# A change to a kernel

A Trainium2 kernel in Tile. Each change is traced through the code before it is run; then its result is given, and at the end why.

## The inputs

From the reference program:

~~~python
D_MODEL = 1024
BATCH = 1
SEQ = 1024
DEPTH = 2
DEC_BATCH = 8
DEC_SEQ = 8
PAST_LEN = 512
PAGE_SIZE = 128
N_META = 16
N_A_LAYERS = DEPTH // 2
N_B_LAYERS = DEPTH - N_A_LAYERS
H_A = 8
DK_A = D_MODEL // (2 * H_A)
DV_A = D_MODEL // H_A
CHUNK_A = 64
GATE_CAP = 15.0
H_B = 16
DH_B = D_MODEL // H_B
Q_BLOCK = 128
D_FF = -(-8 * D_MODEL // (3 * 256)) * 256
EPS = 1e-6
kernel_name = 'fox_mlstm_yoco_step'
_drawn_inputs = setup_inputs
def setup_inputs(seed: int = 0) -> dict:
    key = jax.random.key(seed)
    ks = jax.random.split(key, 32)
    f32 = jnp.float32
    n_pages = PAST_LEN // PAGE_SIZE
    n_phys = (DEC_BATCH * n_pages * 5) // 4
    HK, HV, HD = H_A * DK_A, H_A * DV_A, H_B * DH_B
    def nrm(k, shape, scale=1.0):
        return jax.random.normal(k, shape, f32) * scale
    def gain(k, shape):
        return 1.0 + 0.05 * jax.random.normal(k, shape, f32)
    page_table = jax.random.permutation(ks[8], n_phys)[:DEC_BATCH * n_pages].reshape(DEC_BATCH, n_pages).astype(jnp.int32)
    return {
        'x_prompt': nrm(ks[0], (BATCH, SEQ, D_MODEL)),
        'x_sample': nrm(ks[1], (DEC_BATCH, DEC_SEQ, D_MODEL)),
        'state_C': nrm(ks[2], (N_A_LAYERS, DEC_BATCH, H_A, DK_A, DV_A), 0.5),
        'state_n': nrm(ks[3], (N_A_LAYERS, DEC_BATCH, H_A, DK_A), 0.5),
        'state_m': nrm(ks[4], (N_A_LAYERS, DEC_BATCH, H_A)),
        'cache_k': nrm(ks[5], (n_phys, PAGE_SIZE, H_B, DH_B)),
        'cache_v': nrm(ks[6], (n_phys, PAGE_SIZE, H_B, DH_B)),
        'cache_logf': jax.nn.log_sigmoid(3.0 + nrm(ks[7], (n_phys, PAGE_SIZE, H_B))),
        'page_table': page_table,
        'meta_tokens': nrm(ks[9], (N_META, D_MODEL)),
        'norm_a': gain(ks[10], (N_A_LAYERS, D_MODEL)),
        'w_in_a': nrm(ks[11], (N_A_LAYERS, D_MODEL, 2 * HK + 2 * HV + 2 * H_A), D_MODEL ** -0.5),
        'b_ig_a': nrm(ks[12], (N_A_LAYERS, H_A), 0.5),
        'b_fg_a': 3.0 + nrm(ks[13], (N_A_LAYERS, H_A), 0.5),
        'mh_norm_a': gain(ks[14], (N_A_LAYERS, H_A, DV_A)),
        'w_out_a': nrm(ks[15], (N_A_LAYERS, HV, D_MODEL), HV ** -0.5),
        'norm_kv': gain(ks[16], (D_MODEL,)),
        'w_kvf': nrm(ks[17], (D_MODEL, 2 * HD + H_B), D_MODEL ** -0.5),
        'b_fg_b': 3.0 + nrm(ks[18], (H_B,), 0.5),
        'k_norm_b': gain(ks[19], (DH_B,)),
        'norm_b': gain(ks[20], (N_B_LAYERS, D_MODEL)),
        'w_qo_b': nrm(ks[21], (N_B_LAYERS, D_MODEL, HD + D_MODEL), D_MODEL ** -0.5),
        'q_norm_b': gain(ks[22], (N_B_LAYERS, DH_B)),
        'w_out_b': nrm(ks[23], (N_B_LAYERS, HD, D_MODEL), HD ** -0.5),
        'norm_ffn': gain(ks[24], (DEPTH, D_MODEL)),
        'w_gate_up': nrm(ks[25], (DEPTH, D_MODEL, 2 * D_FF), D_MODEL ** -0.5),
        'w_down': nrm(ks[26], (DEPTH, D_FF, D_MODEL), D_FF ** -0.5),
        'norm_final': gain(ks[27], (D_MODEL,)),
    }
def setup_inputs(seed=0):
    import zlib
    import numpy as np
    out = dict(_drawn_inputs(seed))
    spreads = {}
    factors = {'cache_logf': 2.945, 'norm_b': 8.0, 'q_norm_b': 8.0}
    for name, (base, spread) in spreads.items():
        noise = np.random.default_rng([zlib.crc32(name.encode()), seed]).standard_normal(out[name].shape)
        drawn = base * np.exp(spread * noise) if base else spread * noise
        out[name] = __import__('jax').numpy.asarray(drawn.astype(out[name].dtype))
    for name, factor in factors.items():
        out[name] = (out[name] * factor).astype(out[name].dtype)
    return out
~~~

## The kernel

This version passes the check below. Parts that the changes do not touch are left out, as marked.

~~~python
from contextlib import ExitStack
import concourse.bass as bass
import concourse.tile as tile
from concourse import mybir
from concourse.masks import make_identity
F32 = mybir.dt.float32
F32R = mybir.dt.float32r
I32 = mybir.dt.int32
AF = mybir.ActivationFunctionType
ALU = mybir.AluOpType
AX = mybir.AxisListType
PSUM = bass.MemoryType.PSUM
DRAM = bass.MemoryType.DRAM
P = 128
D = 1024
KT = D // P
NB, NQ = 8, 8
NS = NB * NQ
NM = 16
SEQ = 1024
T0 = NS + NM
T = T0 + SEQ
NP = NM + SEQ
TT = [(0, T0)] + [(T0 + P * i, T0 + P * (i + 1)) for i in range(SEQ // P)]
NT = len(TT)
GRP = [(0, 1, 2), (3, 4, 5), (6, 7, 8)]
TS = [(TT[g[0]][0], TT[g[-1]][1]) for g in GRP]
SL = max(b - a for a, b in TS)
HA, DK, DV = 8, 64, 128
HB, DH = 16, 64
DFF = 2816
NF = DFF // P
PAGE, NPG = 128, 4
PAST = PAGE * NPG
EPS = 1e-6
CAP = 15.0
# ... lines 37 to 42 stand in the diff
        self.n = 0
    def pool(self, name, bufs=1, **kw):
        if kw.get("space") is not DRAM:
            kw.setdefault("reuse_waits", "tile")
        return self.tc.tile_pool(name=name, bufs=bufs, **kw)
    def uid(self, s):
        self.n += 1
        return f"{s}_{self.n}"
    def mm3(self, ps, sh, sl, mh, ml, first, last):
        mm = self.nc.tensor.matmul
        mm(ps, sh, mh, start=first, stop=False)
        mm(ps, sh, ml, start=False, stop=False)
        mm(ps, sl, mh, start=False, stop=last)
    def consts(self):
        nc, I = self.nc, self.I
        c = self.ctx.enter_context(self.pool("const"))
        self.dram = self.ctx.enter_context(self.tc.tile_pool(name="scr", bufs=1, space=DRAM))
# ... lines 60 to 62 left out
        self.ones = c.tile([P, P], F32, name="ones")
        nc.vector.memset(self.ones, 1.0)
        self.eps = c.tile([P, 1], F32, name="eps")
        nc.vector.memset(self.eps, EPS)
        self.gain = c.tile([P, NG], F32, name="gain")
# ... lines 68 to 70 left out
        with self.pool("g0") as gp, self.pool("g0p", space=PSUM) as pp:
            rows = gp.tile([NG, P], F32, name="grows")
            for at, src, n in (
                (G_A, I["norm_a"][0], 8), (G_F, I["norm_ffn"].rearrange("l d -> (l d)"), 16),
                (G_KV, I["norm_kv"], 8), (G_B, I["norm_b"][0], 8), (G_FIN, I["norm_final"], 8),
                (G_MH, I["mh_norm_a"][0].rearrange("h d -> (h d)"), 8),
            ):
                nc.scalar.dma_start(rows[at : at + n, :], src.rearrange("(k p) -> k p", p=P))
            ps = pp.tile([P, NG], F32, name="gps")
            nc.tensor.transpose(ps, rows, self.ident[:NG, :NG])
            nc.vector.tensor_copy(self.gain, ps)
    def wpools(self, ctx, raw, split, **side):
        self.wp = ctx.enter_context(self.pool(self.uid("wpool"), **(side or {"side": "right"})))
        self.wbufs = (raw, split)
    def load_w(self, pieces, g=None, nk=KT, keep=None):
        nc = self.nc
        n = sum(p.shape[1] for p in pieces)
        new = lambda pool, nm, dt, bufs: pool.tile([P, max(nk * n, self.wmin)], dt, name=self.uid(nm), tag=nm, bufs=bufs)[
            :, : nk * n].rearrange("p (k n) -> p k n", k=nk)
        if self.slots:
            x = self.slot
            cut = lambda t: t[:, : nk * n].rearrange("p (k n) -> p k n", k=nk)
            raw = cut(self.slots[x % 2])
            self.slot += 1
        else:
            raw = new(self.wp, "wraw", F32, self.wbufs[0])
        if self.slots and not keep:
            hi, lo = (cut(self.slots[y]) for y in (2 + x % 4, 6 + x % 4))
        else:
            pool, bufs = (keep, 1) if keep else (self.wp, self.wbufs[1])
            hi, lo = (new(pool, nm, F32R, bufs) for nm in ("whi", "wlo"))
        o = 0
        for p in pieces:
            w = p.shape[1]
            nc.sync.dma_start(raw[:, :, o : o + w], p.rearrange("(k p) n -> p k n", p=P))
            o += w
        if g is None:
            self.split(raw, hi, lo)
        else:
            for k in range(nk):
                gk = self.gain[:, g + k : g + k + 1]
                nc.scalar.activation(hi[:, k], raw[:, k], AF.Copy, scale=gk)
                nc.vector.scalar_tensor_tensor(out=lo[:, k], in0=raw[:, k], scalar=gk, in1=hi[:, k].bitcast(F32),
                                               op0=ALU.mult, op1=ALU.subtract)
        return hi, lo
    def split(self, src, hi, lo):
        self.nc.scalar.copy(hi, src)
        self.nc.vector.tensor_tensor(out=lo, in0=src, in1=hi.bitcast(F32), op=ALU.subtract)
    def log_sigmoid(self, pool, x, shape, tag):
# ... lines 120 to 126 left out
        nc.vector.tensor_tensor(out=z, in0=z, in1=e, op=ALU.mult)
        nc.vector.tensor_tensor(out=q, in0=z, in1=z, op=ALU.mult)
        nc.vector.tensor_scalar(out=w, in0=q, scalar1=2.0 / 17, scalar2=2.0 / 15, op0=ALU.mult, op1=ALU.add)
        for k in (13, 11, 9, 7, 5, 3, 1):
            nc.vector.tensor_tensor(out=w, in0=w, in1=q, op=ALU.mult)
            nc.vector.tensor_scalar(out=w, in0=w, scalar1=2.0 / k, scalar2=None, op0=ALU.add)
        nc.vector.tensor_tensor(out=w, in0=w, in1=z, op=ALU.mult)
        nc.vector.scalar_tensor_tensor(out=x, in0=x, scalar=0.0, in1=w, op0=ALU.min, op1=ALU.subtract)
    def new_x(self, t):
        n = TS[t][1] - TS[t][0]
        self.X[t] = tuple(
            self.xp.tile([P, KT, n], F32R, name=self.uid(f"x{t}{s}"), tag=f"x{t}{s}") for s in "hl"
        )
        return self.X[t]
    def x_tile(self, i, k):
        t = i // 3
        o = TS[t][0]
        a, b = TT[i][0] - o, TT[i][1] - o
        xh, xl = self.X[t]
        return xh[:, k, a:b], xl[:, k, a:b]
    def fm_cols(self, ps, wh, wl, t):
        xh, xl = self.X[t]
        for k in range(KT):
            self.mm3(ps, wh[:, k, :], wl[:, k, :], xh[:, k, :], xl[:, k, :], k == 0, k == KT - 1)
    def tm_proj(self, pieces, g, pp, tag, bufs, evac, then=None):
        n = sum(p.shape[1] for p in pieces)
        halves = [
            self.load_w([p[z * 512 : (z + 1) * 512] for p in pieces], None if g is None else g + 4 * z, nk=4)
            for z in range(2)
        ]
        for i, (t0, t1) in enumerate(TT):
            m = t1 - t0
            ps = pp.tile([P, 512], F32, name=self.uid("tmps"), tag=tag, bufs=bufs)
            for k in range(KT):
                wh, wl = halves[k // 4]
                xh, xl = self.x_tile(i, k)
                self.mm3(ps[:m, :n], xh, xl, wh[:, k % 4, :], wl[:, k % 4, :], k == 0, k == KT - 1)
            evac(i, m, ps)
            if then and i % 3 == 2:
                then(i // 3)
    def add_sq(self, H, t, m, sp, x):
        nc = self.nc
        t0, t1 = TS[t]
        n = t1 - t0
        if x == 0:
            self.sums[t] = sp.tile([P, SL], F32, name=self.uid("ns"), tag="ns", bufs=2)
            nc.scalar.activation(self.sums[t][:, :n], H[t][:, m], AF.Square)
            return
        sq = sp.tile([P, SL], F32, name=self.uid("nq"), tag="nq", bufs=2)[:, :n]
# ... lines 176 to 182 stand in the diff
        ps = pp.tile([P, 512], F32, name=self.uid("nps"), tag="n")
        nc.tensor.matmul(ps[:, :n], self.ones, self.sums[t][:, :n], start=True, stop=True)
        r = sp.tile([P, SL], F32, name=self.uid("nr"), tag="nr")[:, :n]
        nc.scalar.activation(r, ps[:, :n], AF.Sqrt, scale=1.0 / D, bias=self.eps)
        for i in GRP[t]:
            yield
            rs = r[:, TT[i][0] - t0 : TT[i][1] - t0]
            nc.vector.reciprocal(rs, rs)
# ... lines 191 to 197 stand in the diff
                for k in range(2):
                    nc.vector.scalar_tensor_tensor(
                        out=y[:, k], in0=H[t][:, 2 * z + k], scalar=self.gain[:, g + 2 * z + k : g + 2 * z + k + 1],
                        in1=r, op0=ALU.mult, op1=ALU.mult)
# ... lines 202 to 207 stand in the diff
        self.hD = self.dram.tile([P, KT, T], F32, name="hD")
        self.X = {}
        self.wmin = 0
        self.slots = None
        cy, cb = ExitStack(), ExitStack()
        with ExitStack() as c1:
            self.xp = c1.enter_context(self.pool("x"))
            with ExitStack() as c2:
                vp = c2.enter_context(self.pool("vH"))
                vt = [vp.tile([P, 3 * HA * (DV + 1)], F32, name=f"vA{t}") for t in range(3)]
                heads = self.phase_a(vt)
                H = [v[:, : KT * (t1 - t0)].rearrange("p (k n) -> p k n", k=KT) for v, (t0, t1) in zip(vt, TS)]
                self.mlp(H, I["w_out_a"][0], 0, heads, cb)
            ys = cy.enter_context(self.pool("yS")).tile([P, KT, T0], F32, name="yS")
            self.phase_b(ys, cy.enter_context(self.pool("wg7")), cb)
            self.attend_prompt(ys)
            cy.close()
            hp = c1.enter_context(self.pool("H"))
            H = [hp.tile([P, KT, t1 - t0], F32, name=f"Ht{t}") for t, (t0, t1) in enumerate(TS)]
            self.mlp(H, I["w_out_b"][0], 1)
    def mlp(self, H, w, l, heads=None, cb=None):
        nc = self.nc
# ... lines 230 to 235 stand in the diff
            wp = cw.enter_context(self.pool(self.uid("slots"), side="right"))
            self.slot = 0
            slots = {x: wp.tile([P, max(self.wmin, KT * P)], F32 if x < 2 else F32R, name=self.uid("slot"))
                     for x in (range(10) if cb else (*range(2, 10), 0, 1))}
            with ExitStack() as c:
                gp = c.enter_context(self.pool(self.uid("gh")))
                wp = c.enter_context(self.pool(self.uid("wo")))
                pp = c.enter_context(self.pool(self.uid("po"), bufs=3, space=PSUM))
                load = lambda e, t: e.dma_start(H[t], self.hD[:, :, TS[t][0] : TS[t][1]])
                ws = []
                for m in range(KT):
                    cut = lambda a: a[:, : KT * P].rearrange("p (k n) -> p k n", k=KT)
                    if cb:
                        raw = wp.tile([P, KT, P], F32, name=self.uid("woraw"), tag="raw", bufs=1) if m < 4 else cut(slots[m % 2])
                    else:
                        raw = cut(slots[1 - m % 2])
                    nc.sync.dma_start(raw, w[:, m * P : (m + 1) * P].rearrange("(k p) n -> p k n", p=P))
                    if (m < 4) == bool(cb):
                        both = wp.tile([P, 2, KT, P], F32R, name=self.uid("wo2"), tag="both", bufs=4)
                        ws.append((both[:, 0], both[:, 1]))
                    else:
                        ws.append((cut(slots[2 + m % 4]), cut(slots[6 + m % 4])))
                    self.split(raw, *ws[m])
                    t = m // 3
                    if m in (1, 4, 7) and (t == 0 or not heads):
                        load(nc.gpsimd if heads else nc.sync, t)
                def unit(t, m, x):
                    n = TS[t][1] - TS[t][0]
                    ps = pp.tile([P, 512], F32, name=self.uid("pops"), tag="po")
# ... lines 265 to 271 stand in the diff
                    for x in range(3):
                        unit(0, x, x)
                        for _ in range(2):
                            gate(1)
                    while gate(1):
                        pass
                    load(nc.gpsimd, 1)
                    H2 = [2]
                    for t, m in ((0, 3), (1, 0), (1, 1), (0, 4), (1, 2), (0, 5), (1, 3), (0, 6), (1, 4), (0, 7), (1, 5),
                                 (1, 6), (1, 7)):
                        unit(t, m, m)
                        if not gate(2) and H2:
                            load(nc.gpsimd, H2.pop())
                    run = (x for t in range(2) for x in norm(t))
                else:
                    for m in range(KT):
                        unit(0, m, m)
                    run = norm(0)
                    for m in range(KT):
                        unit(1, m, m)
                        next(run, None)
# ... lines 293 to 318 stand in the diff
        return f
    return deco
@_add(Net)
def load_x(self):
    nc, I = self.nc, self.I
    with self.pool("lx", bufs=2) as lp, self.pool("lxp", bufs=2, space=PSUM) as pp:
        gr = lp.tile([P, D], F32, name="gr", bufs=1)
        nc.scalar.dma_start(gr, I["norm_a"][0].partition_broadcast(P))
        for i, (t0, t1) in enumerate(TT):
            n = t1 - t0
            if i % 3 == 0:
                self.new_x(i // 3)
            xin = lp.tile([P, D], F32, name="xin", bufs=3)
# ... lines 332 to 336 left out
            xn = lp.tile([P, D], F32, name="xn")
            r = lp.tile([P, 2], F32, name="r0")
            nc.scalar.activation(xn[:n], xin[:n], AF.Square, accum_out=r[:n, 0:1])
            nc.scalar.activation(r[:n, 1:2], r[:n, 0:1], AF.Sqrt, scale=1.0 / D, bias=self.eps[:n])
            nc.vector.reciprocal(r[:n, 1:2], r[:n, 1:2])
            nc.vector.scalar_tensor_tensor(out=xn[:n], in0=xin[:n], scalar=r[:n, 1:2], in1=gr[:n], op0=ALU.mult,
                                           op1=ALU.mult)
            hs = lp.tile([P, KT, P], F32, name="hs")
            for g in range(2):
                ks = slice(4 * g, 4 * g + 4)
# ... lines 347 to 350 left out
                o = t0 - TS[i // 3][0]
                xh, xl = self.X[i // 3]
                self.split(ps[:, :, :n], xh[:, ks, o : o + n], xl[:, ks, o : o + n])
# ... lines 354 to 357 left out
                (nc.scalar.copy if g else nc.vector.tensor_copy)(hs[:, ks, :n], ps[:, :, :n])
            nc.gpsimd.dma_start(self.hD[:, :, t0:t1], hs[:, :, :n])
@_add(Net)
def phase_a(self, vt):
    nc, I, O = self.nc, self.I, self.O
    w_in = I["w_in_a"][0]
    qkD = self.dram.tile([8, P, T], F32, name="qkD")
    ogD = self.dram.tile([8, P, T], F32, name="ogD")
    v = lambda i: vt[i // 3][:, i % 3 * HA * (DV + 1) : (i % 3 + 1) * HA * (DV + 1)].rearrange(
        "p (h d) -> p h d", h=HA)
    with ExitStack() as c3:
# ... lines 369 to 373 left out
        self.fin = (tm, den, ssq)
# ... lines 375 to 381 left out
        with ExitStack() as cw, self.pool("ppA0", bufs=4, space=PSUM) as pp:
            self.wpools(cw, 3, 4)
            self.load_x()
            for c in (3, 0, 1, 2):
                c0 = 2 * HA * DK + 256 * c
# ... lines 387 to 392 left out
        pp = c3.enter_context(self.pool("ppA", bufs=2, space=PSUM))
        self.wpools(c3, 2, 3, side="left")
        self.cache_prep()
        def qk_out():
            for m in range(8):
                wh, wl = self.load_w([w_in[:, m * P : (m + 1) * P]])
# ... lines 399 to 413 left out
        def gates_out():
            get = lambda m: self.load_w([w_in[:, (16 + m) * P : (17 + m) * P]])
            ws = [get(0)]
            for m in range(8):
                wh, wl = ws[m]
                for t, (t0, t1) in enumerate(TS):
                    n = t1 - t0
                    ps = pp.tile([P, 512], F32, name=self.uid("mmA"), tag="mmA")
                    xh, xl = self.X[t]
# ... lines 423 to 432 left out
        def heads(gp, pp, tag="gh", op=None):
# ... lines 434 to 454 left out
    nc, I = self.nc, self.I
# ... lines 456 to 468 left out
        on = sp.tile([P, PAST], F32, name="cso")
        ps = pp.tile([P, 512], F32, name="csps")
        for n in range(NPG):
            nc.tensor.transpose(ps[:, n * P : n * P + P], lp[:, n].rearrange("p b h -> p (b h)"), self.ident)
        nc.scalar.activation(lt, ps, AF.Copy, scale=-1.0)
# ... lines 474 to 480 left out
    nc, I, O = self.nc, self.I, self.O
    tm, den, ssq = self.fin
    if True:
        bias = kp.tile([P, 16], F32, name="gbias")
# ... lines 485 to 593 left out
    nc, I, O = self.nc, self.I, self.O
# ... lines 595 to 597 left out
        for _ in range(n):
# ... lines 599 to 606 left out
        load = lambda i: self.chunk_load(i, sets[i % 3], *args)
# ... lines 608 to 663 left out
    ps = pp.tile([P, P], F32, name="nnp", tag="cps")
# ... lines 665 to 671 left out
def chunk_load(self, i, rp, pp, kp, C, v, qkD, eD, wD, tm, eb=None):
    nc = self.nc
    t0, t1 = TT[i]
# ... lines 675 to 685 left out
    return dict(qk=qk, eb=eb, qw=qw, kw=kw)
@_add(Net)
def first_load(self, R, sp):
    nc, I = self.nc, self.I
# ... lines 690 to 703 left out
    ps = pp.tile([P, 512], F32, name="n0p", tag="sps")
# ... lines 705 to 753 left out
        ps = pp.tile([P, 2, DV + 1], F32, name=f"cp{i}{z}", tag="cps")
# ... lines 755 to 766 left out
def chunk_out(self, i, R, rp, pp, kp, C, v, qkD, eD, wD, tm, den, ssq, f, sp=None, exp=None):
# ... lines 768 to 770 left out
    at, qw = R["eb"], R["qw"]
    W = 96
    nps = []
    def done(ps, g, hs):
        hx = slice(hs[0], hs[0] + 3, 2)
        nc.vector.tensor_copy(den[:L, i, hx], ps[:L, :, DV])
        if i == 0:
            y = R["y"][g]
            nc.scalar.copy(y[:L], ps[:L, :, :DV])
            nps.append((y, hx))
        else:
            nc.scalar.copy(v(i)[:L, hx, :DV], ps[:L, :, :DV])
    new = lambda g: pp.tile([P, 2, DV + 1], F32, name=f"nps{i}{g}", tag="nps")
# ... lines 784 to 831 left out
def first_states(self, R, sp, pp, v, wcS, bm, f):
# ... lines 833 to 847 left out
    for y, hx in R["nps"]:
        nc.gpsimd.tensor_copy(v(0)[:L, hx, :DV], y[:L])
# ... lines 850 to 856 left out
    ps = pp.tile([P, P], F32, name="nnp", tag="cps")
# ... lines 858 to 864 left out
def norm_heads(self, t, v, rp):
    nc = self.nc
    tm, den, ssq = self.fin
    g = slice(3 * t, 3 * t + 3)
    rd = rp.tile([P, 3, HA], F32, name=f"rd{t}", tag="rd", bufs=1)
    f = rp.tile([P, 3, HA], F32, name=f"fA{t}", tag="fA", bufs=1)
    nc.vector.scalar_tensor_tensor(out=rd, in0=den[:, g], scalar=-1.0, in1=den[:, g], op0=ALU.mult, op1=ALU.max)
    nc.vector.tensor_tensor(out=rd, in0=rd, in1=tm[:, g, 32:40], op=ALU.max)
    nc.vector.reciprocal(rd, rd)
    nc.vector.tensor_tensor(out=f, in0=ssq[:, g], in1=rd, op=ALU.mult)
    nc.vector.tensor_tensor(out=f, in0=f, in1=rd, op=ALU.mult)
    nc.scalar.activation(f, f, AF.Sqrt, scale=1.0 / DV, bias=self.eps)
    yield
    nc.vector.reciprocal(f, f)
    nc.vector.tensor_tensor(out=f, in0=f, in1=rd, op=ALU.mult)
    for x, i in enumerate(GRP[t]):
        L = TT[i][1] - TT[i][0]
        nc.vector.tensor_tensor(
            out=v(i)[:L, :, :DV], in0=v(i)[:L, :, :DV], in1=f[:L, x, :].unsqueeze(2).broadcast_to([L, HA, DV]),
            op=ALU.mult)
        yield
@_add(Net)
def gate_head(self, t, h, v, og, gp, pp, tag):
    nc = self.nc
    yh, yl = self.X[t] if h else self.new_x(t)
    g0, g1 = TS[t]
    n = g1 - g0
    ps = pp.tile([P, 512], F32, name=self.uid("ghps"), tag=tag)
    for i in GRP[t]:
        t0, t1 = TT[i]
        nc.tensor.transpose(ps[:, t0 - g0 : t1 - g0], v(i)[: t1 - t0, h, :DV], self.ident[: t1 - t0, : t1 - t0])
    y = gp.tile([P, SL], F32, name=self.uid("yg"), tag="yg", bufs=3)
    nc.vector.scalar_tensor_tensor(out=y[:, :n], in0=ps[:, :n], scalar=self.gain[:, G_MH + h : G_MH + h + 1],
# ... lines 898 to 974 stand in the diff
    self.nc.scalar.dma_start(g, self.I["norm_final"].partition_broadcast(P))
    return g
@_add(Net)
def final(self, H, t, gr, sp, pools):
    nc, O = self.nc, self.O
    pp, pn = pools
    s0 = TS[t][0]
    ss = pn.tile([P, 512], F32, name=self.uid("fss"), tag="n")
    r = sp.tile([P, 3], F32, name=self.uid("fr"), tag="fr", bufs=2)
    nc.vector.memset(r, 1.0)
    tiles = [(x, i, TT[i][0], TT[i][1]) for x, i in enumerate(GRP[t])]
    turned = []
# ... lines 987 to 994 stand in the diff
            if (x, g) == (0, 1):
                for y, _, a, b in tiles:
                    nc.tensor.matmul(ss[: b - a, y : y + 1], self.sums[t][:, a - s0 : b - s0], self.ones[:, 0:1],
                                     start=True, stop=True)
                    nc.scalar.activation(r[: b - a, y : y + 1], ss[: b - a, y : y + 1], AF.Sqrt, scale=1.0 / D,
                                         bias=self.eps[: b - a])
                nc.vector.reciprocal(r, r)
            if x == 0 and g == 0:
                continue
            for xx, gg in (((0, 0), (0, 1)) if x == 0 else ((x, g),)):
# ... lines 1005 to 1017 stand in the diff
    self.value_scratch()
# ... lines 1019 to 1028 stand in the diff
                self.mm3(ps[:m, :256], xh, xl, wh[:, k % 4, :], wl[:, k % 4, :], k == 0, k == KT - 1)
            nc.scalar.copy(vs[:m, x], ps[:m, :256])
            for _ in norm:
                pass
        self.value_rows(vs, 3 * t, slice(0, 256))
@_add(Net)
def value_scratch(self):
    scr = lambda n, s: self.dram.tile(s, F32, name=n)
    self.vD = scr("vD", [NP, D])
    self.vsD = scr("vsD", [NS, D])
@_add(Net)
def value_rows(self, t, i0, cs):
    O = self.O
    n = t.shape[1]
    flat = lambda a: a.rearrange("t h d -> t (h d)")
    for po, so in ((flat(O["p_v"][0]), flat(O["s_v"].rearrange("b t h d -> (b t) h d"))), (self.vD, self.vsD)):
# ... lines 1045 to 1051 left out
def phase_b(self, ys, w7, cb):
    nc, I, O = self.nc, self.I, self.O
    wkv, wqo = I["w_kvf"], I["w_qo_b"][0]
    scr = lambda n, s: self.dram.tile(s, F32, name=n)
    self.kD, self.qD = ([scr(n + z, [8, P, NP]) for z in "hl"] for n in ("kD", "qD"))
    self.kS, self.qS = (scr(n, [8, P, T0]) for n in ("kS", "qS"))
    self.og2D = scr("og2D", [8, P, T])
# ... lines 1059 to 1062 left out
    with self.pool("fb", bufs=2) as fp, self.pool("fbp", bufs=2, space=PSUM) as pp:
        gn = fp.tile([P, DH], F32, name="gk", bufs=1)
        nc.scalar.dma_start(gn, I["k_norm_b"].partition_broadcast(P))
        gc = fp.tile([P, 2], F32, name="gqk", bufs=1)
# ... lines 1067 to 1070 left out
        lf = fp.tile([P, NT, HB], F32, name="lfB", bufs=1)
# ... lines 1072 to 1076 left out
        flat = lambda a: a.rearrange("t h d -> t (h d)")
        for c in (3, 1, 2):
            vs = fp.tile([P, NT, 256], F32, name=f"vst{c}", tag="vst")
# ... lines 1080 to 1093 left out
        for w, g, gi, dst, dstS in ((wkv, G_KV, 0, self.kD, self.kS), (wqo, G_B, 1, self.qD, self.qS)):
            gcol = gc[:, gi : gi + 1]
            for c in range(4):
                raw = fp.tile([P, NT, 256], F32, name=self.uid("raw"), tag="raw")
                nc.gpsimd.memset(raw[NS:, 0, :], 0.0)
                ss = fp.tile([P, NT, 4], F32, name=self.uid("ss"), tag="ss")
# ... lines 1100 to 1106 left out
                def turn(q, v4, c=c, raw=raw, gi=gi, gcol=gcol, dst=dst, dstS=dstS):
                    for hp in range(2):
# ... lines 1109 to 1116 left out
                        hi = fp.tile([P, SL], F32R, name=self.uid("bhi"), tag="bhi")
                        lo = fp.tile([P, SL], F32R, name=self.uid("blo"), tag="blo")
# ... lines 1119 to 1148 left out
        ps = pp.tile([P, 512], F32, name="og0ps", tag="b", bufs=4)
# ... lines 1150 to 1179 left out
    self.slots = None
@_add(Net)
def forget(self, lf):
    nc, I, O = self.nc, self.I, self.O
# ... lines 1184 to 1200 left out
        on = fp.tile([HB, NP], F32, name="onB")
# ... lines 1202 to 1205 left out
        ps = pp.tile([P, 8, HB], F32, name="fgcq", tag="fg")
# ... lines 1207 to 1210 left out
def softmax_rows(self, pool, s, n, mx, cq, tag, bufs=3, divide=True):
# ... lines 1212 to 1223 left out
    nc, I, O = self.nc, self.I, self.O
# ... lines 1225 to 1228 left out
    on = sp.tile([P, NQ], F32, name="cson")
# ... lines 1230 to 1290 left out
    nc, I, O = self.nc, self.I, self.O
# ... lines 1292 to 1301 left out
        for _ in range(n):
            next(fill, None)
    def load(b):
        if b:
            self.load_page(sk, b)
        nck = s2.tile([P, PAST], F32, name=f"nck{b}", tag="nck")
        (nc.sync if b else nc.scalar).dma_start(nck, self.csE[b])
        vp = []
        for n in range(NPG):
            p = s2.tile([P, D], F32, name=f"vp{b}{n}", tag="vp", bufs=6)
            nc.sync.dma_start(p, I["cache_v"][bass.DynSlice(self.pages[b * NPG + n], 1)].rearrange(
                "a p h d -> (a p) (h d)"))
            vp.append(p)
        Q = qb[b % 2]
        for z in range(2):
            r = slice(z * 64, z * 64 + 64)
            for u in range(2):
                c = (2 * u + z) * NQ
                nc.vector.tensor_copy(Q[r, u::2, c : c + NQ], qt[r, u::2, b * NQ : (b + 1) * NQ])
        rows[b] = dict(kp=self.page.pop(b), vp=vp, nck=nck, Q=Q)
# ... lines 1322 to 1332 left out
            R["ps"] = pp.tile([P, PAST], F32, name=f"sps{b}", tag="s", bufs=1)
        for u in range(2):
            for c in range(4):
                nc.tensor.matmul(R["ps"][32 * c : 32 * c + 32, n * PAGE : (n + 1) * PAGE], R["Q"][:, 2 * c + u, :],
                                 R["kT", n][:, 2 * c + u, :], start=(u == 0), stop=(u == 1))
# ... lines 1338 to 1340 left out
        pn = R["pn"] = pp.tile([P, 512], F32, name=f"spn{b}", tag="sn", bufs=1)
# ... lines 1342 to 1346 left out
        nc.vector.tensor_tensor_reduce(out=s[:, :PAST], in0=R["ps"], in1=R["nck"], scale=1.0, scalar=NEG, op0=ALU.add,
                                       op1=ALU.max, accum_out=mx[:, 0:1])
# ... lines 1349 to 1353 left out
        s, pn = R["s"], R["pn"]
        pt = R["pt"] = s2.tile([P, 5, P], F32, name=f"ptS{b}", tag="ptS", bufs=1)
        ps = pp.tile([P, 4, P], F32, name=f"ptp{b}", tag="kt")
# ... lines 1357 to 1361 left out
    def product(b):
        R = rows[b]
        pt = R["pt"]
        po = R["po"] = pp.tile([P, 512], F32, name=f"po{b}", tag="po", bufs=1)
        for n in range(NPG + 1):
            for c in range(4):
                src, m = (R["vp"][n], P) if n < NPG else (vn, NS)
                nc.tensor.matmul(po[32 * c : 32 * c + 32, :256], pt[:m, n, 32 * c : 32 * c + 32],
                                 src[:, 256 * c : 256 * c + 256], start=(n == 0), stop=(n == NPG))
        od = s2.tile([P, 4, DH], F32, name=f"od{b}", tag="od", bufs=1)
        nc.vector.scalar_tensor_tensor(out=od, in0=po[:, :256].rearrange("p (x d) -> p x d", x=4), scalar=R["r"],
                                       in1=dm, op0=ALU.mult, op1=ALU.mult)
        o1 = R["o1"] = s2.tile([P, DH], F32, name=f"o1{b}", tag="o1", bufs=1)
        nc.vector.tensor_reduce(out=o1, in_=od.rearrange("p x d -> p d x"), op=ALU.add, axis=AX.X)
# ... lines 1376 to 1429 left out
        nm = sp.tile([P, NM], F32, name=f"nm{g}")
# ... lines 1431 to 1442 left out
        pn = pp.tile([P, 512], F32, name=f"mps{g}", tag="sn", bufs=1)
# ... lines 1444 to 1462 left out
    for _ in fill:
# ... lines 1464 to 1500 left out
        def place_k(hp, nm=None):
# ... lines 1502 to 1528 left out
        first, firstc, firsts = {}, {}, {}
# ... lines 1530 to 1532 left out
        first[1], firstc[1] = place_k(1), place_c(1)
# ... lines 1534 to 1541 left out
        first[0] = [place_k(0, "qh")]
# ... lines 1543 to 1577 left out
                    ps = [pp.tile([P, 512], F32, name=f"sp{hp}_{qb}_{c}_{z}", tag="sp", bufs=3) for z in range(2)]
# ... lines 1579 to 1759 left out
    arrays, I, O = {}, {}, {}
# ... lines 1761 to 1763 left out
        I[name] = nc.dram_tensor(f"in_{name}", a.shape, _mybir.dt.from_np(a.dtype), kind="ExternalInput").ap()
# ... lines 1765 to 1770 left out
~~~

## The check

Each version is built for the chip and then run in the instruction-level simulator with its race detector on. The run must end, and the outputs must be finite and agree with the reference within bounds. A version can fail by a data race, a semaphore race, a deadlock, NaN or inf, wrong values, a read of memory that it has not written, or a refusal by the build. The simulator fills memory that was never written with NaN and refuses most reads of bytes that still belong to an earlier tile. Tile gives a tile its slot at its first write; tiles of one tag take their slots in the order in which the code first writes them, while other ready work may be reordered; a deadlock over slots is found when the kernel is built.

## Change 1, to the kernel above

~~~diff
--- before.py
+++ after.py
@@ -37,6 +37,33 @@
 NEG = -1.0e30
 G_A, G_F, G_KV, G_B, G_FIN, G_MH = 0, 8, 24, 32, 40, 48
 NG = 56
+class PairWeights:
+    def __init__(self, net, w, slots, H):
+        self.net, self.w = net, w
+        cut = lambda t, a=0: t[:, a : a + KT * P].rearrange("p (k n) -> p k n", k=KT)
+        flat = [h.rearrange("p k n -> p (k n)") for h in H]
+        self.raw = [(cut(slots[0]), cut(slots[1])), (cut(flat[0]), cut(flat[0], KT * P)),
+                    (cut(flat[2], 4 * SL), cut(flat[1], 2 * KT * P))]
+        self.both = [(cut(slots[2 + i]), cut(slots[6 + i])) for i in range(4)]
+    def load(self, x):
+        c0 = x % 2 * DFF + x // 2 * 2 * P
+        for i, r in enumerate(self.raw[x % 3]):
+            self.net.nc.sync.dma_start(r, self.w[:, c0 + i * P : c0 + i * P + P].rearrange("(k p) n -> p k n", p=P))
+    def split(self, x, i):
+        self.net.split(self.raw[x % 3][i], *self.both[i])
+    def sums(self, x):
+        r1, r2 = self.raw[x % 3]
+        (a11, a12), (a21, a22) = ((r[:, :4], r[:, 4:]) for r in (r1, r2))
+        tt = self.net.nc.gpsimd.tensor_tensor
+        tt(out=a22, in0=a21, in1=a22, op=ALU.add)
+        tt(out=a21, in0=a11, in1=a21, op=ALU.subtract)
+        tt(out=a11, in0=a22, in1=a11, op=ALU.subtract)
+        tt(out=a12, in0=a12, in1=a11, op=ALU.subtract)
+    def split_sums(self, x):
+        for i in range(2):
+            self.net.split(self.raw[x % 3][i], *self.both[2 + i])
+    def parts(self, x):
+        return self.both[:2], self.both[2:]
 class Net:
     def __init__(self, ctx, tc, I, O):
         self.ctx, self.tc, self.nc, self.I, self.O = ctx, tc, tc.nc, I, O
@@ -176,7 +203,7 @@
         nc.scalar.activation(sq, H[t][:, m], AF.Square)
         s = self.sums[t][:, :n]
         (nc.vector if x == KT - 1 else nc.gpsimd).tensor_tensor(out=s, in0=s, in1=sq, op=ALU.add)
-    def norm_x(self, H, t, g, sp, pp):
+    def norm_x(self, H, t, g, sp, pp, inplace=False):
         nc = self.nc
         t0, t1 = TS[t]
         n = t1 - t0
@@ -191,7 +218,7 @@
         xh, xl = self.new_x(t)
         for z in range(4):
             ks = slice(2 * z, 2 * z + 2)
-            y = sp.tile([P, 2, SL], F32, name=self.uid("ny"), tag="ny", bufs=3)[:, :, :n]
+            y = H[t][:, ks] if inplace else self.ny(self.uid("ny"))[:, :, :n]
             if g is None:
                 nc.vector.tensor_tensor(out=y, in0=H[t][:, ks], in1=r.unsqueeze(1).broadcast_to([P, 2, n]), op=ALU.mult)
             else:
@@ -202,6 +229,41 @@
             nc.scalar.copy(xh[:, ks, :], y)
             yield
             nc.vector.tensor_tensor(out=xl[:, ks, :], in0=y, in1=xh[:, ks, :].bitcast(F32), op=ALU.subtract)
+    def norm_two(self, H, g, sp, pp, Tx):
+        nc = self.nc
+        y1, y2 = H[1], H[2]
+        ps = pp.tile([P, 512], F32, name=self.uid("nps"), tag="n")
+        nc.tensor.matmul(ps[:, :SL], self.ones, self.sums[2], start=True, stop=True)
+        r = sp.tile([P, SL], F32, name=self.uid("nr"), tag="nr")
+        nc.scalar.activation(r, ps[:, :SL], AF.Sqrt, scale=1.0 / D, bias=self.eps)
+        for x in range(3):
+            yield
+            nc.vector.reciprocal(r[:, x * P : x * P + P], r[:, x * P : x * P + P])
+        xh, xl = self.new_x(2)
+        lo, hi = slice(0, 4), slice(4, 8)
+        for k in range(KT):
+            nc.vector.scalar_tensor_tensor(out=y2[:, k], in0=y2[:, k], scalar=self.gain[:, g + k : g + k + 1], in1=r,
+                                           op0=ALU.mult, op1=ALU.mult)
+        yield
+        sub = lambda e, o, a, b: e.tensor_tensor(out=o, in0=a, in1=b, op=ALU.subtract)
+        sub(nc.vector, y1[:, lo], y2[:, lo], y1[:, lo])
+        t2 = []
+        for z in range(2):
+            t = self.ny(self.uid("t2"))
+            sub(nc.vector, t, y2[:, 4 + 2 * z : 6 + 2 * z], y1[:, 2 * z : 2 * z + 2])
+            self.split(t, *(y[:, 2 * z : 2 * z + 2] for y in Tx[2]))
+            t2.append(t)
+        yield
+        for z in range(2):
+            ks = slice(2 * z, 2 * z + 2)
+            sub(nc.gpsimd, y2[:, ks], y2[:, 4 + 2 * z : 6 + 2 * z], y2[:, ks])
+            self.split(y2[:, ks], xh[:, ks], xl[:, ks])
+        self.split(y1[:, lo], *Tx[1])
+        for z in range(2):
+            ks = slice(4 + 2 * z, 6 + 2 * z)
+            sub(nc.gpsimd, y1[:, ks], y1[:, ks], t2[z])
+            self.split(y1[:, ks], *(y[:, 2 * z : 2 * z + 2] for y in Tx[4]))
+        self.split(y2[:, hi], xh[:, hi], xl[:, hi])
     def run(self):
         nc, tc, I, O, ctx = self.nc, self.tc, self.I, self.O, self.ctx
         self.consts()
@@ -230,6 +292,7 @@
         self.sums = {}
         with self.pool(self.uid("nsp")) as sp, self.pool(self.uid("npp"), bufs=2, space=PSUM) as pn, \
                 self.tc.manual_schedule(engines={mybir.EngineType.PE}):
+            self.ny = lambda nm: sp.tile([P, 2, SL], F32, name=nm, tag="ny", bufs=3)
             if cb:
                 self.wmin = 4 * 272
             cw = cb or ExitStack()
@@ -265,7 +328,11 @@
                     self.fm_cols(ps[:, :n], *ws[m], t)
                     nc.vector.tensor_tensor(out=H[t][:, m], in0=H[t][:, m], in1=ps[:, :n], op=ALU.add)
                     self.add_sq(H, t, m, sp, x)
-                norm = lambda t: self.norm_x(H, t, G_F + 8 * l, sp, pn)
+                    if t == 2:
+                        nc.gpsimd.dma_start(self.hD[:, m, TS[t][0] : TS[t][1]], H[t][:, m])
+                    elif x == KT - 1:
+                        nc.gpsimd.dma_start(self.hD[:, :, TS[t][0] : TS[t][1]], H[t])
+                norm = lambda t: self.norm_x(H, t, G_F + 8 * l, sp, pn, inplace=t == 1)
                 if heads:
                     gate = heads(gp, c.enter_context(self.pool("ghp", bufs=2, space=PSUM)), "gh",
                                  lambda n: sp.tile([P, 2, SL], F32, name=n, tag="ny", bufs=3)[:, 0])
@@ -293,26 +360,32 @@
                     for _ in run:
                         pass
                     run = norm(1)
-                first = []
+                weights = PairWeights(self, self.I["w_gate_up"][l], slots, H)
                 for x, m in enumerate((4, 5, 6, 7, 0, 1, 2, 3) if cb else range(KT)):
                     unit(2, m, x)
                     for _ in range(2):
                         next(run, None)
-                    if x in (3, 5):
-                        self.slots = slots
-                        first.append(self.load_w([self.I["w_gate_up"][l][:, (x == 5) * DFF : (x == 5) * DFF + P]]))
+                    if x == 3:
+                        weights.load(0)
+                    elif x == 5:
+                        weights.split(0, 0)
+                        weights.split(0, 1)
+                        weights.sums(0)
                 for _ in run:
                     pass
+                weights.split_sums(0)
+                self.slots = slots
             with cw if not cb else ExitStack():
                 each = lambda t, m: self.add_sq(H, t, m, sp, m)
+                begin = lambda Tx: self.norm_two(H, G_F + 8 * l, sp, pn, Tx)
                 if cb:
                     def after(t):
                         nc.gpsimd.dma_start(self.hD[:, :, TS[t][0] : TS[t][1]], H[t])
                         return self.norm_x(H, t, None, sp, pn)
-                    self.ffn(H, l, first, norm(2), each, after, self.first_values)
+                    self.ffn(H, l, weights, begin, each, after, self.first_values)
                 else:
                     fin = self.final_setup(sp)
-                    self.ffn(H, l, first, norm(2), each, None, lambda fp, pp, last: self.final(H, last, fin, sp, (pp, pn)))
+                    self.ffn(H, l, weights, begin, each, None, lambda fp, pp, last: self.final(H, last, fin, sp, (pp, pn)))
 def _add(cls):
     def deco(f):
         setattr(cls, f.__name__, f)
@@ -898,77 +971,165 @@
                                    in1=og[:, :n], op0=ALU.mult, op1=ALU.mult)
     self.split(y[:, :n], yh[:, h, :], yl[:, h, :])
 @_add(Net)
-def ffn(self, H, l, first, begin, each, after, end):
+def ffn(self, H, l, weights, begin, each, after, end):
     nc, I = self.nc, self.I
-    wg, wd = I["w_gate_up"][l], I["w_down"][l]
-    CH = 2
-    with self.pool(f"ffn{l}", bufs=2) as fp, self.pool(f"ffnp{l}", bufs=3, space=PSUM) as pp:
-        acts = {}
-        def gate_up(f):
-            ah = fp.tile([P, T], F32R, name=f"ah{l}_{f}", tag="ah", bufs=4)
-            al = fp.tile([P, T], F32R, name=f"al{l}_{f}", tag="al", bufs=4)
-            ss = {}
-            w = dict(enumerate(first)) if f == 0 else {}
-            order = [(u, t) for u in range(2) for t in range(3)]
-            if f == 0:
-                order = [(0, 0), (0, 1), (1, 0), (1, 1), (0, 2), (1, 2)]
-            for x, (u, t) in enumerate(order):
-                for _ in range(3 if f == 0 and x in (1, 2) else 99 if f == 0 and x == 3 else 0):
-                    next(begin, None)
-                if u not in w:
-                    c0 = u * DFF + f * P
-                    w[u] = self.load_w([wg[:, c0 : c0 + P]])
-                t0, t1 = TS[t]
-                n = t1 - t0
-                ps = pp.tile([P, 512], F32, name=self.uid("fps"), tag="f")
-                self.fm_cols(ps[:, :n], *w[u], t)
+    wd = I["w_down"][l]
+    size = [b - a for a, b in TS]
+    flat = [h.rearrange("p k n -> p (k n)") for h in H]
+    hT = [self.dram.tile([P, NF, n], F32, name=f"hT{l}_{t}") for t, n in enumerate(size)]
+    with self.pool(f"ffn{l}") as fp, self.pool(f"ffnp{l}", space=PSUM) as pp:
+        Tx = {x: tuple(fp.tile([P, 4, SL], F32R, name=f"T{l}_{x}{s}") for s in "hl") for x in (2, 1, 4)}
+        fs = [fp.tile([P, SL], F32, name=f"fs{l}_{x}") for x in range(3)]
+        fs += [flat[0][:, 2048 : 2048 + SL]] + [flat[2][:, a : a + SL] for a in (0, SL, 2 * SL, 3 * SL, 2560)]
+        fs += [flat[1][:, a * SL : a * SL + SL] for a in range(5)]
+        turn = [0]
+        def place():
+            turn[0] += 1
+            return fs[(turn[0] - 1) % len(fs)]
+        begin = begin(Tx)
+        bank = lambda nm, tag: pp.tile([P, 512], F32, name=self.uid(nm), tag=tag, bufs=2 if tag == "f" else 4)
+        def product(ps, w, x, first):
+            mm = nc.tensor.matmul
+            for k in range(4):
+                for i, (a, b) in enumerate(((0, 0), (0, 1), (1, 0))):
+                    mm(ps, w[a][:, k], x[b][:, k], start=first and k == i == 0, stop=k == 3 and i == 2,
+                       skip_group_check=True)
+        keep = {}
+        def unit(x, hooks):
+            u, f = x % 2, x // 2 * 2
+            a, s = weights.parts(x)
+            half = lambda w, z: tuple(y[:, 4 * z : 4 * z + 4] for y in w)
+            add = lambda o, i, j: nc.vector.tensor_tensor(out=o, in0=i, in1=j, op=ALU.add)
+            def done(t, i, o, src):
+                n = size[t]
                 if u == 0:
-                    s = fp.tile([P, SL], F32, name=self.uid("fs"), tag="fs", bufs=4)
-                    nc.scalar.activation(s[:, :n], ps[:, :n], AF.Silu)
-                    ss[t] = s
+                    nc.scalar.activation(o[:, :n], src[:, :n], AF.Silu)
+                    keep[t, i] = o
                 else:
-                    s = ss[t]
-                    nc.vector.tensor_tensor(out=s[:, :n], in0=ps[:, :n], in1=s[:, :n], op=ALU.mult)
-                    self.split(s[:, :n], ah[:, t0:t1], al[:, t0:t1])
-            acts[f] = (ah, al)
-        def down(c0, c1):
-            last = c1 - c0 > 1
-            hv = [[self.load_w([wd[c * CH * P : (c + 1) * CH * P, z * 512 : z * 512 + 512]], nk=CH)
-                   for c in range(c0, c1)] for z in range(2)]
-            nk = CH * (c1 - c0)
-            steps = iter(())
-            for z0 in ((None,) if last else (0, 1)):
-                for t, (t0, t1) in enumerate(TS):
-                    for m in (range(8) if last else range(4 * z0, 4 * z0 + 4)):
-                        ms = slice((m % 4) * P, (m % 4) * P + P)
-                        ps = pp.tile([P, 512], F32, name=self.uid("dps"), tag="d")
-                        o = ps[:, : t1 - t0]
-                        for k in range(nk):
-                            wh, wl = hv[m // 4][k // CH]
-                            ah, al = acts[c0 * CH + k]
-                            self.mm3(o, wh[:, k % CH, ms], wl[:, k % CH, ms], ah[:, t0:t1], al[:, t0:t1], k == 0,
-                                     k == nk - 1)
-                        nc.vector.tensor_tensor(out=H[t][:, m], in0=H[t][:, m], in1=o, op=ALU.add)
-                        if last:
-                            each(t, m)
-                            next(steps, None)
-                            if after is None and t and m == 1:
-                                end(fp, pp, t - 1)
-                    if last and after is None:
-                        if t == 2:
-                            end(fp, pp, t)
-                    elif last:
-                        for _ in steps:
-                            pass
-                        steps = after(t)
-            if last and after:
-                end(fp, pp, steps)
-        NC = NF // CH
-        for f in range(NF):
-            gate_up(f)
-            if f >= CH and f % CH == 0 and f // CH < NC - 1:
-                down(f // CH - 1, f // CH)
-        down(NC - 2, NC)
+                    nc.vector.tensor_tensor(out=o[:, :n], in0=src[:, :n], in1=keep[t, i][:, :n], op=ALU.mult)
+                    nc.sync.dma_start(hT[t][:, f + i], o[:, :n])
+            def whole(i):
+                ps = bank("fps", "f")
+                self.fm_cols(ps[:, : size[0]], *a[i], 0)
+                done(0, i, place() if u == 0 else keep[0, i], ps)
+            x1, x2 = self.X[1], self.X[2]
+            b = {}
+            v = {}
+            def m1():
+                b[1] = bank("m1", "d")[:, :SL]
+                product(b[1], half(a[0], 0), half(x1, 0), True)
+                v["c"] = place()
+                nc.scalar.copy(v["c"], b[1])
+            def m2():
+                product(b[1], half(a[0], 1), half(x1, 1), False)
+                done(1, 0, place() if u == 0 else keep[1, 0], b[1])
+            def m6():
+                b[2] = bank("m6", "d")[:, :SL]
+                product(b[2], half(s[0], 0), Tx[2], True)
+                add(v["c"], v["c"], b[2])
+            def m7():
+                b[3] = bank("m7", "d")[:, :SL]
+                product(b[3], half(s[1], 0), half(x2, 0), True)
+                v["u"] = place()
+                add(v["u"], v["c"], b[3])
+            def m5():
+                b[4] = bank("m5", "d")[:, :SL]
+                product(b[4], half(s[1], 1), Tx[1], True)
+                add(v["u"], v["u"], b[4])
+                done(2, 1, v["u"], v["u"])
+            def m4():
+                product(b[3], half(a[1], 1), Tx[4], False)
+                o = place()
+                add(o, v["c"], b[3])
+                done(1, 1, o, o)
+            def m3():
+                product(b[4], half(s[0], 1), half(x2, 1), False)
+                add(v["c"], v["c"], b[4])
+                done(2, 0, v["c"], v["c"])
+            steps = [lambda: whole(0), lambda: whole(1), m1, m6, m2, m7, m5, m4, m3]
+            if x == 0:
+                steps = [steps[y] for y in (0, 2, 1, 4, 3, 5, 6, 7, 8)]
+            for y, g in enumerate(steps):
+                g()
+                for h in hooks.get(y, ()):
+                    h()
+        xt = [[self.X[t][z] for z in range(2)] for t in range(3)]
+        cut = lambda ts, n: [tuple(y[:, i * 2 * SL : i * 2 * SL + 2 * SL] for y in ts) for i in range(n)]
+        hp = {}
+        spl = lambda t: [y.rearrange("p k n -> p (k n)") for y in t]
+        def places():
+            new = [[self.xp.tile([P, KT, size[t]], F32R, name=self.uid(f"hx{t}{z}"), tag=f"x{t}{z}") for z in "hl"]
+                   for t in range(3)]
+            x0, x1, x2 = (cut(spl(new[t]), n) for t, n in ((0, 3), (1, 4), (2, 4)))
+            a = [y for x in (2, 1, 4) for y in cut(spl(Tx[x]), 2)] + x2
+            return [x0 + x1 + a[:4], a[4:] + x1 + a[:1], a[1:] + a[:1] + a[1:2]], a[2]
+        NC = NF // 2
+        seq = [(t, z, c) for t in range(3) for z in range(2)
+               for c in ((*range(1, NC), 0) if (t, z) == (2, 1) else range(NC))]
+        where = []
+        wpart, hpart = {}, {}
+        def fetch(i):
+            if i >= len(seq):
+                return
+            t, z, c = seq[i]
+            if not where:
+                where.extend(places())
+            if z == 0 or (t, c) == (2, 0):
+                n = size[t]
+                r = self.ny(f"hr{l}_{i}").rearrange("p k n -> p (k n)")[:, : 2 * n].rearrange("p (k n) -> p k n", k=2)
+                nc.gpsimd.dma_start(r, hT[t][:, 2 * c : 2 * c + 2])
+                y = where[1] if z else where[0][t][c]
+                hpart[t, c] = tuple(p[:, : 2 * n].rearrange("p (k n) -> p k n", k=2) for p in y)
+                self.split(r, *hpart[t, c])
+            wpart[i] = self.load_w([wd[2 * c * P : 2 * c * P + 2 * P, 512 * z : 512 * z + 512]], nk=2)
+        ahead = 2
+        for x in range(NF):
+            hooks = {}
+            if x == 0:
+                weights.load(1)
+                weights.load(2)
+                hooks = {0: [lambda: [next(begin, None) for _ in range(3)]], 1: [lambda: list(begin)]}
+            elif x + 2 < NF:
+                weights.load(x + 2)
+            if x + 1 < NF:
+                hooks.setdefault(4, []).append(lambda x=x: weights.split(x + 1, 0))
+                hooks.setdefault(7, []).extend([lambda x=x: weights.split(x + 1, 1), lambda x=x: weights.sums(x + 1)])
+                hooks.setdefault(8, []).append(lambda x=x: weights.split_sums(x + 1))
+            else:
+                hooks = {4: [lambda: fetch(0)], 7: [lambda: fetch(1)]}
+                self.slot = 0
+            unit(x, hooks)
+        for t in range(3):
+            nc.gpsimd.dma_start(H[t], self.hD[:, :, TS[t][0] : TS[t][1]])
+        steps = iter(())
+        acc = {}
+        for i, (t, z, c) in enumerate(seq):
+            fetch(i + ahead)
+            n = size[t]
+            lead, last = i % NC == 0, i % NC == NC - 1
+            wh, wl = wpart.pop(i)
+            ah, al = hpart[t, c]
+            for m in range(4):
+                if lead:
+                    acc[m] = bank("dps", "d")
+                o = acc[m][:, :n]
+                ms = slice(m * P, m * P + P)
+                for k in range(2):
+                    self.mm3(o, wh[:, k, ms], wl[:, k, ms], ah[:, k], al[:, k], lead and k == 0, last and k == 1)
+                if last:
+                    nc.vector.tensor_tensor(out=H[t][:, 4 * z + m], in0=H[t][:, 4 * z + m], in1=o, op=ALU.add)
+                    each(t, 4 * z + m)
+            if z == 0:
+                next(steps, None)
+            if last and z == 1:
+                for _ in steps:
+                    pass
+                steps = after(t) if after else end(fp, pp, t)
+        if after:
+            end(fp, pp, steps)
+        else:
+            for _ in steps:
+                pass
 @_add(Net)
 def final_setup(self, sp):
     g = sp.tile([P, D], F32, name="gfin")
@@ -987,8 +1148,8 @@
     for x, i, t0, t1 in tiles:
         L = t1 - t0
         for g in range(2):
-            ps = (pn.tile([P, 512], F32, name=self.uid("fin"), tag="n") if (x, g) == (1, 1) else
-                  pp.tile([P, 512], F32, name=self.uid("fin"), tag="f"))
+            d = t == 2 and x
+            ps = pp.tile([P, 512], F32, name=self.uid("fin"), tag="d" if d else "f", bufs=4 if d else 2)
             for k in range(4):
                 nc.tensor.transpose(ps[:L, k * P : k * P + P], H[t][:, 4 * g + k, t0 - s0 : t1 - s0], self.ident)
             turned.append(ps)
@@ -1005,13 +1166,14 @@
                 _, ii, a, b = tiles[xx]
                 L = b - a
                 gs = slice(gg * 512, gg * 512 + 512)
-                o = sp.tile([P, 2, SL], F32, name=self.uid("ny"), tag="ny", bufs=3).rearrange("p k t -> p (k t)")[:, :512]
+                o = self.ny(self.uid("ny")).rearrange("p k t -> p (k t)")[:, :512]
                 nc.vector.scalar_tensor_tensor(out=o[:L], in0=turned[2 * xx + gg][:L], scalar=r[:L, xx : xx + 1],
                                                in1=gr[:L, gs], op0=ALU.mult, op1=ALU.mult)
                 if ii == 0:
                     nc.sync.dma_start(O["y_sample"].rearrange("b t d -> (b t) d")[:, gs], o[:NS])
                 else:
                     nc.sync.dma_start(O["y_prompt"][0, (ii - 1) * P : ii * P, gs], o)
+        yield
 @_add(Net)
 def first_values(self, fp, pp, norm):
     nc = self.nc
@@ -1019,10 +1181,10 @@
     w = self.I["w_kvf"]
     halves = [self.load_w([w[z * 512 : (z + 1) * 512, D : D + 256]], G_KV + 4 * z, nk=4) for z in range(2)]
     for t in range(3):
-        vs = fp.tile([P, T], F32, name=f"vf{t}", tag="ah", bufs=4)[:, :768].rearrange("p (i d) -> p i d", i=3)
+        vs = self.ny(f"vf{t}").rearrange("p k t -> p (k t)").rearrange("p (i d) -> p i d", i=3)
         for x, i in enumerate(GRP[t]):
             m = TT[i][1] - TT[i][0]
-            ps = pp.tile([P, 512], F32, name=self.uid("tmps"), tag="f")
+            ps = pp.tile([P, 512], F32, name=self.uid("tmps"), tag="f", bufs=2)
             for k in range(KT):
                 wh, wl = halves[k // 4]
                 xh, xl = self.x_tile(i, k)
~~~

### Trace

1. The diff, hunk by hunk.
   - `PairWeights`: three raw buffer pairs, `raw[0]` in slots 0 and 1, `raw[1]` in H[0], `raw[2]` in H[2] and H[1]; `both` in slots 2 to 9.
   - `norm_x`: an `inplace` option, writing y into H[t].
   - `norm_two`: a new generator that normalises H[2] and forms the combinations T1..T4, writing H[1], H[2], X[2] and Tx.
   - `mlp`: `self.ny`, copies of H to `hD`, and `PairWeights` in place of `first`.
   - `ffn`: rewritten with seven products per pair, `hT` in DRAM, temporaries `fs` inside H, PSUM tags "f" (2) and "d" (4), and a down projection from `hT`.
   - `final`: tags changed, and a generator now. `first_values`: `ny` in place of `ah`.

2. The algebra of `sums`. a11, a12 are the K halves of block f; a21, a22 those of block f+1. The lines give a22 := a21+a22 (S1), a21 := a11-a21 (S3), a11 := S1-a11 (S2), a12 := a12-S2 (S4). `split_sums` puts (S2, S4) in `both[2]` and (S3, S1) in `both[3]`. `m6` uses S2 with `Tx[2]`, `m7` S3 with X[2] low, `m5` S1 with `Tx[1]`, `m4` a22 with `Tx[4]`, `m3` S4 with X[2] high. This is Winograd's form, provided the T's are right.

3. The T's in `norm_two`. y1 low becomes y2lo-y1lo = T1; `t` = y2hi-T1 = T2; y2 low becomes y2hi-y2lo = T3; y1 high becomes y1hi-T2 = -T4. `m4` adds a22·(-T4) onto P7 in `b[3]`, giving P1+P6+P7-P4, which is block f+1 for t=1. `m5` and `m3` give the two t=2 blocks. The algebra closes.

4. Space. The old `ffn` pool held 8 x 4416 + 4 x 1536 = 41472 bytes per partition. The new one holds six Tx of 4 x 384 x 4 = 6144, which is 36864, plus three fs of 1536 = 4608: 41472 again. PSUM: 2 + 4 + 2 of tag "n" = 8 banks. No refusal from either.

5. Slots during `mlp`. `weights.load(0)` at x=3 writes slots 0 and 1, whose output-weight splits are already done. `split(0, ...)` at x=5 writes slots 2, 6, 3, 7. With `cb` these hold m=4 and 5, consumed at x=0 and 1; without it they hold m=0 and 1, consumed likewise. `split_sums(0)` comes after all units. This closes.

6. The overlay in H. Sizes: TS gives 336, 384, 384, so H[0] is 2688 elements, H[1] and H[2] 3072 each. `raw[1]` is H[0][0:2048]. `raw[2]` is `cut(flat[2], 4 * SL)`, H[2][1536:2560], and `cut(flat[1], 2 * KT * P)`, H[1][2048:3072]. The `fs` places are H[0][2048:2432], H[2][0:1536], H[2][2560:2944] and H[1][0:1920]. All are in bounds, and no place meets a raw buffer.

7. Is H dead when the overlays are written? The residual is saved to `hD`: per m for t=2, whole for t=0 and t=1 at `x == KT - 1`, before the in-place norm of t=1. H[0] is last read by `norm(0)` and its store, both traced before `ffn`. So `load(1)` into H[0] is safe.

8. `load(2)`. In `ffn`, `begin = begin(Tx)` calls the lambda that returns `self.norm_two(...)`. That function has `yield`, so nothing of it has run. At x=0 the code is `weights.load(1)`, `weights.load(2)`, then `hooks = {0: [... next(begin, None) ... range(3)], 1: [lambda: list(begin)]}`, and only then `unit(x, hooks)`. Is `norm_two` finished with H[1] and H[2] when `load(2)` is traced? No: it starts inside `unit(0)`, after `whole(0)`.

9. What `load(2)` writes: `r = self.raw[2 % 3]`, so c0 = 256, and columns 256..383 and 384..511 of the gate weights go to H[2][1536:2560] and H[1][2048:3072]. In rows of 384, that is k=4, k=5 and most of k=6 of H[2], and the last third of k=5 plus k=6 and 7 of H[1].

10. What `norm_two` then reads: `in0=y2[:, k]` for k in 0..7, where `y2 = H[2]`. For k=4, 5 and 256 columns of 6 this is now raw weight data times gain and r. `sub(nc.gpsimd, y1[:, ks], y1[:, ks], t2[z])` for ks 4..7 likewise reads weights in place of the normalised x1. Tile orders by traced accesses, so the DMA waits for the earlier users of H, and `norm_two` waits for the DMA. Nothing reloads H from `hD` before; the loads stand after the loop over x.

11. The reverse damage: `norm_two` then writes y2[:, 4..7] and y1[:, 4..7], over the weights just loaded. `split(2, 0)` and `split(2, 1)`, at x=1, read those bytes as gate weights of blocks 2 and 3, although `norm_two` has overwritten them. `load(2)` is not repeated; at x=1 the branch calls `load(3)`, into `raw[0]`.

12. Could the scheduler save it? The write and the reads touch the same tile bytes, so the dependency is fixed in traced order, DMA first. The order is deterministic and raises no race.

13. Is the result finite? The weights are about 1/32 in size, r comes from `sums[2]` computed earlier and is positive, and the activations are of order one. The wrong block-2 and block-3 products reach tens; SiLU and the later norms stay finite. Every byte read has been written and belongs to the live H tiles, so neither NaN nor a stale-tile refusal follows.

14. The rest, briefly. `fetch(0)` at hook 4 of x=21 writes slots 2 and 6 after `m2`, the last user of a[0]; `fetch(1)` at hook 7 writes slots 3 and 7 after `m4`. `places()` yields 11 entries per t: 3+4+4, 6+4+1, 9+1+1. The entry shared for t=2 (a[1], c=0 and c=10) is refilled at the end of z=1, matching `(*range(1, NC), 0)`. Four "d" banks cover `b[1]` to `b[4]`, each released inside its unit. The 14 `fs` places outlast the nine used per pair. No cycle appears.

15. Forecast: the build and the run should end, but in both layers a large part of the t=2 activations and of the combinations for t=1 is replaced by weights, and two of the 22 gate blocks by activations. This holds on every schedule. The first failure expected is finite outputs far from the reference.

Verdict before the run: it gives wrong values (chance of passing: 3 in 100).

### Result

The version deadlocked.

~~~text
DeadlockException: Deadlock detected!
Tile x2h_435_5774 (needed by I-5807, InstTensorCopy from kernel.py::144) is waiting for a slot of tag 'x2h' of pool 'x' (bufs=1); all of that tag's slots are held by x2h_355_4966.
If the tiles on a line above must be live at the same time, raise bufs= for their tag or give some of them another tag.
  line 1929, in kernel: with tile.TileContext(nc) as tc:
~~~

## Trying a fix

`x2h_435_5774`, first written by the `scalar.copy` of `split` (line 144), waits for the single `x2h` slot held by `x2h_355_4966`. `unit(0)` takes `x1, x2 = self.X[1], self.X[2]` before its hooks run `norm_two`, whose `new_x(2)` replaces `X[2]`. So `m7` and `m3` read the old tile. The fifth place, `v["u"]` of `m7`, is `H[2][0:384]`; its `add` waits for the blocked copy, which reads `y2[:, 0:2]`. `m5` adds `b[4]` into `v["u"]`, and `m3` accumulates into `b[4]` afterwards. Hence the old tile's last reader waits for the new tile. A repair must look `X[2]` up in `m7` and `m3`; a second buffer would leave wrong operands. The slip of order in step 8 needs `load(2)` moved behind `list(begin)`.

~~~diff
--- before.py
+++ after.py
@@ -1013,5 +1013,5 @@
                 self.fm_cols(ps[:, : size[0]], *a[i], 0)
                 done(0, i, place() if u == 0 else keep[0, i], ps)
-            x1, x2 = self.X[1], self.X[2]
+            x1 = self.X[1]
             b = {}
             v = {}
@@ -1030,5 +1030,5 @@
             def m7():
                 b[3] = bank("m7", "d")[:, :SL]
-                product(b[3], half(s[1], 0), half(x2, 0), True)
+                product(b[3], half(s[1], 0), half(self.X[2], 0), True)
                 v["u"] = place()
                 add(v["u"], v["c"], b[3])
@@ -1044,5 +1044,5 @@
                 done(1, 1, o, o)
             def m3():
-                product(b[4], half(s[0], 1), half(x2, 1), False)
+                product(b[4], half(s[0], 1), half(self.X[2], 1), False)
                 add(v["c"], v["c"], b[4])
                 done(2, 0, v["c"], v["c"])
@@ -1088,6 +1088,6 @@
             if x == 0:
                 weights.load(1)
-                weights.load(2)
-                hooks = {0: [lambda: [next(begin, None) for _ in range(3)]], 1: [lambda: list(begin)]}
+                hooks = {0: [lambda: [next(begin, None) for _ in range(3)]],
+                         1: [lambda: list(begin), lambda: weights.load(2)]}
             elif x + 2 < NF:
                 weights.load(x + 2)
~~~

The old `X[2]` now has its last reader in the output projection, so its slot frees before `norm_two` writes the new tile. `load(2)` follows every read that `norm_two` makes of `H[1]` and `H[2]`, and still precedes `split(2, 0)` in unit 1. No space is added. The remaining risk is a later slot cycle in the down projection or over the three `ny` buffers, which the first deadlock could have hidden; the traced orders show none, so passing is likely. Chance of passing: 77 in 100.

The patched version passed the check.

The pass shows that the four hunks together remove the deadlock and give right values; by the code, it is reading `self.X[2]` inside `m7` and `m3` that breaks the slot cycle. The patch cures both faults in the code, though it was not run on a chip. No run tested the `load(2)` hunk alone. It gives up only issuing that load before `norm_two`, an overlap that was never sound. The word "must" in the text before the patch is too strong: running `begin` to its end before `load(2)` and `unit(0)` would also let `x2` name the new tile, though no run tried it.

## Why change 1 failed

From the message and the code: the old tile of a one-slot tag must have no reader that depends on the new tile's first write. Before the change, `fm_cols` looked up `self.X[t]` when called.

From the code: a load into reused bytes of the same tile must be traced after the last read of the old contents. Before the change, these weights did not lie in H.

On a chip. The build stops while the instructions are being ordered, so no program exists and nothing reaches a chip.

The trace in hindsight. Step 2 took `x2` for the current tile: "`m7` S3 with X[2] low" and "`m3` S4 with X[2] high" are false for x=0. So "The algebra closes" in step 3 does not hold there either. Steps 8 to 10 placed `norm_two` inside `unit(0)`, yet never asked what `x2` was bound to. Step 14 said "No cycle appears" after counting places, without following which place `m7` takes.

Steps 8 to 12 found a separate fault that the code supports. The build stopped before it could show, and the patched version mends it too, so no run shows it alone.

Step 9 miscounts: H[1][2048:3072] holds the last 256 of 384 columns of k=5, two thirds, not a third. Step 10's "for ks 4..7" is too wide for H[1], whose k=4 and first third of k=5 the load leaves alone. Step 14 misplaces the refill: for t=2, block c=0 is fetched again into `a[2]`, which `where[1]` names, not into `a[1]`. Step 15's forecasts that the build should end and that wrong outputs would be the first failure are false as well.

To carry over. When a generator that reallocates a one-slot tile is run from hooks inside a function, check whether that function bound the tile handle before the hook, and whether a later read through the old handle depends on the new tile's first write.
